# A change to a kernel

A Trainium2 kernel in Tile. Each change is traced through the code before it is run; then its result is given, and at the end why.

## The inputs

From the reference program:

~~~python
D_MODEL = 2048
BATCH = 1
SEQ = 256
DEPTH = 1
HEAD_DIM = 128
A_HEADS = 4
MOBA_BLOCK = 256
MOBA_TOPK = 3
MOBA_Q_CHUNK = 64
B_HEADS = 4
FOX_Q_BLOCK = 128
CONV_CH = 512
CONV_WIDTH = 31
D_Q_HEADS = 8
D_KV_HEADS = 2
D_HEAD_DIM = 64
WINDOW = 128
N_BUCKETS = 32
MAX_DISTANCE = 1024
N_BIAS_HEADS = A_HEADS + D_Q_HEADS
N_BRANCHES = 4
D_FF = -(-8 * D_MODEL // (3 * 256)) * 256
RMS_EPS = 1e-6
LN_EPS = 1e-5
A_W = A_HEADS * HEAD_DIM
B_W = B_HEADS * HEAD_DIM
D_QW = D_Q_HEADS * D_HEAD_DIM
D_KVW = D_KV_HEADS * D_HEAD_DIM
IN_SPLITS = (A_W, A_W, A_W, B_W, B_W, B_W, B_HEADS, 2 * CONV_CH, D_QW, D_KVW, D_KVW, N_BRANCHES * D_MODEL)
IN_OFFSETS = tuple(int(v) for v in np.cumsum(IN_SPLITS)[:-1])
IN_W = int(sum(IN_SPLITS))
kernel_name = 'hybrid_gated_moba_fox_conformer_swa'
_drawn_inputs = setup_inputs
def setup_inputs(seed: int = 0) -> dict:
    key = jax.random.key(seed)
    ks = jax.random.split(key, 24)
    d = D_MODEL
    return {
        'x': _normal(ks[0], (BATCH, SEQ, d), 1.0),
        'c': _normal(ks[1], (BATCH, d), 1.0),
        'rel_bias': _normal(ks[2], (N_BUCKETS, N_BIAS_HEADS), 0.5),
        'w_mod': _normal(ks[3], (DEPTH, d, 6 * d), 0.5 * d ** -0.5),
        'b_mod': _normal(ks[4], (DEPTH, 6 * d), 0.02),
        'mix_norm_pre': 1.0 + _normal(ks[5], (DEPTH, d), 0.05),
        'mix_norm_post': 1.0 + _normal(ks[6], (DEPTH, d), 0.05),
        'w_in': _normal(ks[7], (DEPTH, d, IN_W), d ** -0.5),
        'fox_bias': jax.random.uniform(ks[8], (DEPTH, B_HEADS), jnp.float32, minval=1.0, maxval=4.0),
        'conv_w': _normal(ks[9], (DEPTH, CONV_WIDTH, CONV_CH), CONV_WIDTH ** -0.5),
        'conv_b': _normal(ks[10], (DEPTH, CONV_CH), 0.02),
        'conv_ln_g': 1.0 + _normal(ks[11], (DEPTH, CONV_CH), 0.05),
        'conv_ln_b': _normal(ks[12], (DEPTH, CONV_CH), 0.02),
        'sinks': _normal(ks[13], (DEPTH, D_Q_HEADS), 1.0),
        'w_branch_a': _normal(ks[14], (DEPTH, A_W, d), A_W ** -0.5),
        'w_branch_b': _normal(ks[15], (DEPTH, B_W, d), B_W ** -0.5),
        'w_branch_c': _normal(ks[16], (DEPTH, CONV_CH, d), CONV_CH ** -0.5),
        'w_branch_d': _normal(ks[17], (DEPTH, D_QW, d), D_QW ** -0.5),
        'w_out': _normal(ks[18], (DEPTH, d, d), d ** -0.5),
        'ffn_norm_pre': 1.0 + _normal(ks[19], (DEPTH, d), 0.05),
        'ffn_norm_post': 1.0 + _normal(ks[20], (DEPTH, d), 0.05),
        'w_ffn_gate': _normal(ks[21], (DEPTH, d, D_FF), d ** -0.5),
        'w_ffn_up': _normal(ks[22], (DEPTH, d, D_FF), d ** -0.5),
        'w_ffn_down': _normal(ks[23], (DEPTH, D_FF, d), D_FF ** -0.5),
    }
def setup_inputs(seed=0):
    import zlib
    import numpy as np
    out = dict(_drawn_inputs(seed))
    spreads = {}
    factors = {'mix_norm_pre': 3.018,
     'mix_norm_post': 3.629,
     'conv_b': 7.81,
     'conv_ln_g': 5.115,
     'conv_ln_b': 27.658,
     'sinks': 22.089,
     'ffn_norm_pre': 2.962,
     'ffn_norm_post': 4.12}
    for name, (base, spread) in spreads.items():
        noise = np.random.default_rng([zlib.crc32(name.encode()), seed]).standard_normal(out[name].shape)
        drawn = base * np.exp(spread * noise) if base else spread * noise
        out[name] = __import__('jax').numpy.asarray(drawn.astype(out[name].dtype))
    for name, factor in factors.items():
        out[name] = (out[name] * factor).astype(out[name].dtype)
    return out
~~~

## The kernel

This version passes the check below.

~~~python
from contextlib import ExitStack
import numpy as np
import concourse.bass as bass
import concourse.bacc as bacc
import concourse.tile as tile
from concourse import mybir
from concourse.bass_utils import run_bass_kernel_spmd
F32 = mybir.dt.float32
F32R = mybir.dt.float32r
AF = mybir.ActivationFunctionType
ALU = mybir.AluOpType
PSUM = bass.MemoryType.PSUM
DRAM = bass.MemoryType.DRAM
P = 128
T = 256
D = 2048
KD = D // P
FF = 5632
KF = FF // P
NF = FF // 512
RMS_EPS = 1e-6
LN_EPS = 1e-5
TAPS = 31
NEG = -3.0e38
NRAW = 4
NSPLIT = 5
NSLOT = 30
STAGES = ((0, 2), (2, 4), (4, 6), (6, 10), (10, 16))
EARLY_GATES = 4
LAG = 2
LEAD = 2
HOP = 3
MLEAD = 1
MAXBG = 2
BUDGET = 1.0
CUT = 0
F_FIRST = 4
F_EARLY = 14
POOL_BACK = 28
POOL_EVERY = 2
ORDER = (2, 0, 1, 3)
PROJ = ("cg", "ca", "dkv", "aq", "ak", "av", "bq", "bk", "bv", "dq")
def _tiles(w):
    k, n = w.shape
    return np.ascontiguousarray(w.reshape(k // P, P, n // 512, 512).transpose(2, 1, 0, 3))
def _cols(v):
    return np.ascontiguousarray(v.reshape(-1, P).T)
def layout(i):
    w_in = np.asarray(i["w_in"])[0]
    off = np.cumsum([0, 512, 512, 512, 512, 512, 512, 4, 1024, 512, 128, 128])
    aq, ak, av, bq, bk, bv, bf, cu, dq, dk, dv, gl = off.tolist()
    hp = np.concatenate([np.concatenate([np.arange(64) + 64 * c, np.arange(64) + 64 * (c + 4)]) for c in range(4)])
    a = {}
    starts = {"cg": cu + 512, "ca": cu, "aq": aq, "ak": ak, "av": av, "bq": bq, "bk": bk, "bv": bv}
    mats = []
    for n in PROJ:
        if n == "dkv":
            continue
        cols = dq + hp if n == "dq" else np.arange(starts[n], starts[n] + 512)
        mats.append(w_in[:, cols])
    for b in ORDER:
        for j in range(4):
            s = gl + 2048 * b + 512 * j
            mats.append(w_in[:, s:s + 512])
    a["w_in"] = np.ascontiguousarray(np.stack(mats).reshape(25, KD, P, 512).transpose(0, 2, 1, 3))
    kv = np.concatenate([np.arange(dk, dk + 128), np.arange(dv, dv + 128), np.arange(bf, bf + 4)])
    a["w_kv"] = np.ascontiguousarray(w_in[:, kv].reshape(KD, P, 260).transpose(1, 0, 2))
    br = [np.asarray(i["w_branch_" + n])[0] for n in "abc"] + [np.asarray(i["w_branch_d"])[0][hp]]
    a["w_br"] = np.stack([_tiles(w) for w in br])
    a["w_out"] = _tiles(np.asarray(i["w_out"])[0])
    a["w_gate"] = _tiles(np.asarray(i["w_ffn_gate"])[0])
    a["w_up"] = _tiles(np.asarray(i["w_ffn_up"])[0])
    a["w_down"] = _tiles(np.asarray(i["w_ffn_down"])[0])
    a["w_mod"] = np.ascontiguousarray(np.asarray(i["w_mod"])[0].T).reshape(96, P, 1, D)
    a["x"] = np.ascontiguousarray(np.asarray(i["x"])[0])
    a["c"] = np.ascontiguousarray(np.asarray(i["c"]).reshape(1, D))
    names = ("b_mod", "mix_norm_pre", "ffn_norm_pre", "mix_norm_post", "ffn_norm_post", "conv_b", "conv_ln_g", "conv_ln_b")
    cols = [_cols(np.asarray(i[n])[0]) for n in names]
    cols.append(np.asarray(i["conv_w"])[0].reshape(TAPS, 4, P).transpose(2, 1, 0).reshape(P, 4 * TAPS))
    a["cols"] = np.ascontiguousarray(np.concatenate(cols, axis=1))
    a["sinks"] = np.ascontiguousarray(np.asarray(i["sinks"])).reshape(1, 8)
    a["fox_b"] = np.ascontiguousarray(np.asarray(i["fox_bias"])).reshape(1, 4)
    a["rel_bias"] = np.ascontiguousarray(np.asarray(i["rel_bias"]))
    f = np.float32
    a["k_ident"] = np.eye(P, dtype=f)
    a["k_tri"] = np.triu(np.ones((P, P), f))
    a["k_sel"] = np.repeat(np.eye(4, dtype=f)[:, :, None], T, axis=2).reshape(4, 1024)
    dist = 255 - np.arange(384)
    limits = np.array([16, 21, 27, 35, 46, 59, 77, 99, 128, 166, 216])
    dd = np.maximum(dist, 0)
    bucket = np.where(dd < 16, dd, 15 + (dd[:, None] >= limits).sum(1))
    hot = np.zeros((32, 384), f)
    hot[bucket, np.arange(384)] = 1.0
    mask = np.zeros((13, 384), f)
    mask[:, dist < 0] = NEG
    mask[4:12, dist >= 128] = NEG
    a["k_hot"] = hot
    a["k_mask"] = mask
    return a
class Kernel:
    def __init__(self, ctx, tc, a, out):
        self.tc, self.nc, self.a, self.out = tc, tc.nc, a, out
        pool = lambda name, bufs, **k: ctx.enter_context(tc.tile_pool(name=name, bufs=bufs, **k))
        self.const = pool("const", 1)
        self.rawp = pool("rawp", NRAW)
        self.splitp = pool("splitp", NSPLIT)
        self.slotp = pool("slotp", NSLOT)
        self.hrp = pool("hrp", 2)
        self.statp = pool("statp", 15)
        self.accp = pool("accp", 2, space=PSUM)
        self.smallp = pool("smallp", 4, space=PSUM)
        self.dramp = pool("dramp", 1, space=DRAM)
        self.count = 0
        self.units, self.subs = [], []
        self.ahead, self.nxt = 0, 0
        self.bg, self.queue = [], []
        ctx.enter_context(tc.manual_schedule())
    def name(self, s):
        self.count += 1
        return f"{s}_{self.count}"
    def slot(self, dt=F32):
        return self.slotp.tile([P, 1024], dt, name=self.name("slot"), tag="slot")
    def small(self):
        return self.smallp.tile([P, 512], F32, name=self.name("ps"), tag="ps")
    def stat(self, n):
        return self.statp.tile([P, n], F32, name=self.name("st"), tag="st")
    def fixed(self, n, dt=F32):
        return self.const.tile([P, n], dt, name=self.name("cst"))
    def const_in(self, key, eng=None):
        src = self.a[key]
        t = self.const.tile(list(src.shape), F32, name="in_" + key)
        (eng or self.nc.gpsimd).dma_start(t, src)
        return t
    def row_in(self, dst, src, n):
        self.nc.gpsimd.dma_start(dst, bass.AP(tensor=src.tensor, offset=src.offset, ap=[[0, P], [1, n]]))
    def unit(self, ap, nk, n):
        self.units.append({"ap": ap, "n": nk * n, "subs": 0})
        return len(self.units) - 1
    def gemm(self, w, k0, k1, n, lhs, post, tail=0, head=0, spare=0):
        state = {}
        subs = []
        for ka in range(k0, k1, 4):
            kb = min(ka + 4, k1)
            u = self.unit(w[:, ka:kb], kb - ka, n)
            for k in range(ka, kb, 2):
                self.units[u]["subs"] += 1
                subs.append({"kind": "w", "u": u, "off": (k - ka) * n, "n": n, "k": k, "ts": (0, 1), "spare": False})
        self.subs += subs
        last = len(subs) - 1
        groups = [subs[:head]] if head else []
        groups += [[x] for x in subs[head:len(subs) - tail]]
        groups += [subs[-tail:]] if tail else []
        for x in subs[:spare]:
            x["spare"] = True
        for g in groups:
            g[0]["events"] = ev = []
            order = [(0, 1)] if len(g) == 1 else [(0,), (1,)]
            for ts in order:
                for x in g:
                    ev.append(self.event(x, ts, state, k0, k1, n, lhs, post, x is subs[-1]))
    def event(self, s, ts, state, k0, k1, n, lhs, post, last):
        def run():
            self.gemm_pe(s, ts, state, k0, k1, n, lhs)
            if last:
                post(state["acc"], ts)
            if 1 in ts:
                s["wh"] = s["wl"] = None
                self.ahead -= not s["spare"]
        return run
    def gemm_pe(self, s, ts, state, k0, k1, n, lhs):
        nc = self.nc
        k = s["k"]
        if k == k0 and 0 in ts:
            state["acc"] = self.accp.tile([P, 2, 512], F32, name=self.name("acc"), tag="acc")
        acc = state["acc"]
        wh = s["wh"].rearrange("p (k n) -> p k n", k=2)
        wl = s["wl"].rearrange("p (k n) -> p k n", k=2)
        for i in range(2):
            xh, xl = lhs(k + i)
            for t in ts:
                for m, (x, w) in enumerate(((xh, wh), (xh, wl), (xl, wh))):
                    nc.tensor.matmul(acc[:, t, :n], lhsT=x[:, t * P:(t + 1) * P], rhs=w[:, i, :],
                                     start=(k + i == k0 and m == 0), stop=(k + i == k1 - 1 and m == 2))
    def mod(self, idx, tail, first=False):
        u = self.unit(self.a["w_mod"][idx], 1, D)
        self.units[u]["subs"] = 1
        self.subs.append({"kind": "m", "u": u, "idx": idx, "tail": tail, "first": first})
    def load(self, u):
        if u < len(self.units):
            d = self.units[u]
            raw = self.rawp.tile([P, 2048], F32, name=self.name("raw"), tag="raw")
            src = d["ap"].rearrange("p k n -> p (k n)")
            self.nc.sync.dma_start(raw[:, :d["n"]], src)
            d["raw"], d["left"] = raw, d["subs"]
    def split(self, q):
        if q >= len(self.subs):
            return
        nc, s = self.nc, self.subs[q]
        d = self.units[s["u"]]
        raw = d["raw"]
        if s["kind"] == "m":
            nc.vector.tensor_tensor_reduce(raw, raw, self.c_act, scale=1.0, scalar=0.0, op0=ALU.mult, op1=ALU.add,
                                           accum_out=self.mcol[:, s["idx"]:s["idx"] + 1])
            if s["first"]:
                for _ in range(2):
                    self.nxt += 1
                    self.split(self.nxt)
            if s["tail"]:
                s["tail"]()
        else:
            n = 2 * s["n"]
            if s["spare"]:
                wh, wl = self.slot(F32R), self.slot(F32R)
            else:
                wh = self.splitp.tile([P, 1024], F32R, name=self.name("wh"), tag="wh")
                wl = self.splitp.tile([P, 1024], F32R, name=self.name("wl"), tag="wl")
                self.ahead += 1
            r = raw[:, s["off"]:s["off"] + n]
            nc.scalar.activation(wh[:, :n], r, AF.Copy)
            eng = nc.gpsimd if s.get("pool") else nc.vector
            eng.tensor_tensor(wl[:, :n], r, wh[:, :n].bitcast(F32), op=ALU.subtract)
            s["wh"], s["wl"] = wh[:, :n], wl[:, :n]
        d["left"] -= 1
        if d["left"] == 0:
            self.load(s["u"] + NRAW)
    def first_loads(self):
        for u in range(1, NRAW):
            self.load(u)
    def drive(self):
        for q, s in enumerate(self.subs):
            if s["kind"] == "m":
                self.fill()
                continue
            for ev in s.get("events", ()):
                self.fill()
                self.step()
                ev()
            if "post" in s:
                s["post"]()
        while self.bg or self.queue:
            self.step()
    def fill(self):
        while self.nxt < len(self.subs):
            s = self.subs[self.nxt]
            if s["kind"] == "w" and not s["spare"] and self.ahead >= NSPLIT:
                return
            self.split(self.nxt)
            self.nxt += 1
    def spawn(self, g, wait=0):
        self.bg.append([g, wait])
    def step(self):
        spent = 0.0
        while self.queue and sum(len(i) > 2 for i in self.bg) < MAXBG:
            self.bg.append([self.queue.pop(0), 0, True])
        for item in list(self.bg):
            if item[1] > 0:
                item[1] -= 1
                continue
            if spent >= BUDGET:
                continue
            try:
                item[1], cost = next(item[0])
                item[1] -= 1
                spent += cost
            except StopIteration:
                self.bg.remove(item)
    def hilo(self, hi, lo, src, scale=None):
        nc = self.nc
        if scale is None:
            nc.scalar.activation(hi, src, AF.Copy)
            nc.vector.tensor_tensor(lo, src, hi.bitcast(F32), op=ALU.subtract)
        else:
            nc.scalar.activation(hi, src, AF.Copy, scale=scale)
            nc.vector.scalar_tensor_tensor(lo, src, scale, hi.bitcast(F32), op0=ALU.mult, op1=ALU.subtract)
    def rstd(self, sums, width, eps):
        nc = self.nc
        n = sums.shape[-1]
        r = self.stat(1)
        if n > 1:
            nc.vector.reduce_sum(r, sums, axis=mybir.AxisListType.X)
        else:
            nc.vector.tensor_copy(r, sums)
        nc.vector.tensor_scalar(r, r, 1.0 / width, eps, op0=ALU.mult, op1=ALU.add)
        nc.scalar.activation(r, r, AF.Sqrt)
        o = self.stat(1)
        nc.vector.reciprocal(o, r)
        return o
    def setup(self):
        nc = self.nc
        row = self.slot()
        rows = [row, self.slot()]
        for h in range(2):
            nc.sync.dma_start(rows[h][0:1], self.a["c"][:, h * 1024:(h + 1) * 1024])
        self.load(0)
        self.x = {}
        for t in range(2):
            for h in range(2):
                s = self.slot()
                nc.sync.dma_start(s, self.a["x"][t * P:(t + 1) * P, h * 1024:(h + 1) * 1024])
                self.x[t, h] = s
        self.ident = self.const_in("k_ident", nc.scalar)
        cols = self.const_in("cols", nc.scalar)
        at = 0
        for n, w in (("b_mod", 96), ("norm_m", KD), ("norm_f", KD), ("post_m", KD), ("post_f", KD),
                     ("conv_b", 4), ("conv_ln_g", 4), ("conv_ln_b", 4), ("conv_w", 4 * TAPS)):
            setattr(self, n, cols[:, at:at + w])
            at += w
        for n in ("m", "f"):
            setattr(self, "A_" + n, self.fixed(KD))
            setattr(self, "B_" + n, self.fixed(KD))
        self.mcol = self.fixed(96)
        self.ones = self.fixed(P)
        nc.vector.memset(self.ones, 1.0)
        self.c_act = self.fixed(D)
        for h in range(4):
            ps = self.small()
            nc.tensor.matmul(ps, lhsT=self.ones[0:1, :], rhs=rows[h // 2][0:1, (h % 2) * 512:(h % 2) * 512 + 512],
                             start=True, stop=True)
            nc.scalar.activation(self.c_act[:, h * 512:(h + 1) * 512], ps, AF.Silu)
    def setup_late(self):
        nc = self.nc
        self.sinks = self.fixed(8)
        self.row_in(self.sinks, self.a["sinks"], 8)
        self.fox_b = self.fixed(4)
        self.row_in(self.fox_b, self.a["fox_b"], 4)
        self.ln_eps = self.fixed(1)
        nc.vector.memset(self.ln_eps, LN_EPS)
        tab = self.slot()
        nc.vector.memset(tab[:32, :13], 0.0)
        nc.gpsimd.dma_start(tab[:32, :12], self.a["rel_bias"])
        nc.gpsimd.dma_start(tab[:32, 512:896], self.a["k_hot"])
        mask = self.slot()
        nc.gpsimd.dma_start(mask[:13, :384], self.a["k_mask"])
        yield 8, 0.0
        ps = self.small()
        nc.tensor.matmul(ps[:13, :384], lhsT=tab[:32, :13], rhs=tab[:32, 512:896], start=True, stop=True)
        yield 1, 0.0
        nc.vector.tensor_tensor(mask[:13, 512:896], ps[:13, :384], mask[:13, :384], op=ALU.add)
        self.rvec = self.dramp.tile([13, 384], F32, name="rvec")
        nc.gpsimd.dma_start(self.rvec, mask[:13, 512:896])
    def bias_tile(self, h0, n):
        s = self.slot()
        v = s[:, :n * 256].rearrange("p (h k) -> p h k", h=n)
        r = self.rvec[:, :]
        self.nc.gpsimd.dma_start(v, bass.AP(tensor=r.tensor, offset=r.offset + h0 * 384, ap=[[1, P], [384, n], [1, 256]]))
        return v
    def sumsq(self, srcs):
        n = len(srcs)
        st = self.stat(n)
        for i, s in enumerate(srcs):
            junk = self.small()
            w = s.shape[-1]
            self.nc.scalar.activation(junk[:, :w], s, AF.Square, accum_out=st[:, i:i + 1])
        return st
    def x_to_xnT(self):
        nc = self.nc
        self.split(self.nxt)
        self.nxt += 1
        xn, self.xnT = {}, [self.slot().rearrange("p (c t) -> p c t", c=4) for _ in range(4)]
        for t in range(2):
            st = self.sumsq([self.x[t, h][:, s * 512:(s + 1) * 512] for h in range(2) for s in range(2)])
            r = self.rstd(st, D, RMS_EPS)
            for h in range(2):
                nc.vector.tensor_scalar(self.x[t, h], self.x[t, h], r, None, op0=ALU.mult)
        for p in range(8):
            ps = self.small().rearrange("p (c t) -> p c t", c=2)
            for c in range(2):
                k = 2 * p + c
                for t in range(2):
                    nc.tensor.transpose(ps[:, c, t * P:(t + 1) * P],
                                        self.x[t, k // 8][:, (k % 8) * P:(k % 8 + 1) * P], self.ident)
            nc.scalar.activation(self.xnT[p // 2][:, (p % 2) * 2:(p % 2) * 2 + 2], ps, AF.Copy)
        self.x = {}
    def mod_chunk(self, n, k):
        nc = self.nc
        sh, sc = (k, KD + k) if n == "m" else (3 * KD + k, 4 * KD + k)
        A, B = getattr(self, "A_" + n)[:, k:k + 1], getattr(self, "B_" + n)[:, k:k + 1]
        v = self.stat(1)
        nc.vector.tensor_scalar(v, self.mcol[:, sc:sc + 1], self.b_mod[:, sc:sc + 1], 1.0, op0=ALU.add, op1=ALU.add)
        nc.vector.tensor_tensor(A, v, getattr(self, "norm_" + n)[:, k:k + 1], op=ALU.mult)
        nc.vector.tensor_tensor(B, self.mcol[:, sh:sh + 1], self.b_mod[:, sh:sh + 1], op=ALU.add)
        if n == "f":
            return
        if k % 4 == 0:
            self.hT.append(tuple(self.slot(F32R).rearrange("p (c t) -> p c t", c=4) for _ in range(2)))
        if k % 2 == 0:
            self.hraw = self.hrp.tile([P, 2, T], F32, name=self.name("hr"), tag="hr")
        nc.vector.tensor_scalar(self.hraw[:, k % 2], self.xnT[k // 4][:, k % 4], A, B, op0=ALU.mult, op1=ALU.add)
        if k % 2:
            hi, lo = self.hT[k // 4]
            o = k % 4 - 1
            self.hilo(hi[:, o:o + 2], lo[:, o:o + 2], self.hraw)
        if k % 4 == 3:
            self.xnT[k // 4] = None
    def lhs_h(self, k):
        hi, lo = self.hT[k // 4]
        return hi[:, k % 4], lo[:, k % 4]
    def proj_post(self, name, n, first, last):
        def post(acc, ts):
            nc = self.nc
            v = acc[:, :, :n]
            if first:
                self.part[name] = self.slot()[:, :2 * n].rearrange("p (t n) -> p t n", t=2)
                if last and name[0] == "g":
                    nc.scalar.activation(self.part[name], v, AF.Tanh, scale=0.5)
                else:
                    nc.scalar.activation(self.part[name], v, AF.Copy)
            else:
                tmp = self.slot()[:, :2 * n].rearrange("p (t n) -> p t n", t=2)
                nc.scalar.activation(tmp, v, AF.Copy)
                nc.gpsimd.tensor_tensor(self.part[name], self.part[name], tmp, op=ALU.add)
                if last and name[0] == "g":
                    nc.scalar.activation(self.part[name], self.part[name], AF.Tanh, scale=0.5)
            if last:
                self.done_proj(name)
        return post
    def done_proj(self, name):
        self.ready.add(name)
        for key, need, fn in self.waiting[:]:
            if need <= self.ready:
                self.waiting.remove((key, need, fn))
                self.queue.append(fn())
    def conv(self):
        nc = self.nc
        g, a = self.part.pop("cg"), self.part.pop("ca")
        nc.scalar.activation(g, g, AF.Tanh, scale=0.5)
        yield 1, 0.0
        for t in range(2):
            nc.vector.scalar_tensor_tensor(a[:, t], g[:, t], 1.0, a[:, t], op0=ALU.add, op1=ALU.mult)
        g = None
        pads = [self.slot()[:, :572].rearrange("p (c t) -> p c t", c=2) for _ in range(2)]
        for h in pads:
            nc.vector.memset(h[:, :, 0:30], 0.0)
        yield HOP, 1.2
        for i in range(2):
            ps = self.small().rearrange("p (c t) -> p c t", c=2)
            for c in range(2):
                for t in range(2):
                    k = 2 * i + c
                    nc.tensor.transpose(ps[:, c, t * P:(t + 1) * P], a[:, t, k * P:(k + 1) * P], self.ident)
            yield 1, 0.0
            nc.scalar.activation(pads[i][:, :, 30:286], ps, AF.Copy, scale=0.5)
        a = None
        yield 1, 0.0
        out = self.slot().rearrange("p (c t) -> p c t", c=4)
        n = 0
        for j in range(TAPS):
            for c in range(4):
                src = pads[c // 2][:, c % 2, j:j + T]
                w = self.conv_w[:, c * TAPS + j:c * TAPS + j + 1]
                if j == 0:
                    nc.vector.tensor_scalar(out[:, c], src, w, self.conv_b[:, c:c + 1], op0=ALU.mult, op1=ALU.add)
                else:
                    nc.vector.scalar_tensor_tensor(out[:, c], src, w, out[:, c], op0=ALU.mult, op1=ALU.add)
                n += 1
                if n % 4 == 0:
                    yield 1, 1.6
        pads = None
        yield HOP, 0.1
        ps = self.small()
        for c in range(4):
            nc.tensor.matmul(ps[:, :T], lhsT=self.ones, rhs=out[:, c], start=(c == 0), stop=(c == 3))
        yield 1, 0.0
        sq = self.slot().rearrange("p (c t) -> p c t", c=4)
        for c in range(4):
            nc.vector.scalar_tensor_tensor(out[:, c], ps[:, :T], -1.0 / 512, out[:, c], op0=ALU.mult, op1=ALU.add)
            nc.scalar.activation(sq[:, c], out[:, c], AF.Square)
            if c == 1:
                yield 1, 0.7
        yield HOP, 0.7
        ps = self.small()
        for c in range(4):
            nc.tensor.matmul(ps[:, :T], lhsT=self.ones, rhs=sq[:, c], start=(c == 0), stop=(c == 3))
        yield 1, 0.0
        r = sq[:, 0]
        nc.scalar.activation(r, ps[:, :T], AF.Sqrt, scale=1.0 / 512, bias=self.ln_eps)
        nc.vector.reciprocal(sq[:, 1], r)
        yield 1, 0.4
        for c in range(4):
            nc.vector.tensor_tensor(out[:, c], out[:, c], sq[:, 1], op=ALU.mult)
            nc.scalar.activation(out[:, c], out[:, c], AF.Silu, scale=self.conv_ln_g[:, c:c + 1],
                                 bias=self.conv_ln_b[:, c:c + 1])
            if c % 2:
                yield 1, 0.7
        hi, lo = (self.slot(F32R).rearrange("p (c t) -> p c t", c=4) for _ in range(2))
        for c in range(0, 4, 2):
            self.hilo(hi[:, c:c + 2], lo[:, c:c + 2], out[:, c:c + 2])
            yield HOP, 0.6
        self.branch[2] = (hi, lo)
    def flip(self, v):
        step, size = v.ap[-1]
        return bass.AP(tensor=v.tensor, offset=v.offset + (size - 1) * step, ap=list(v.ap)[:-1] + [[-step, size]])
    def feature_major(self, src, n, scale, flip=False):
        nc = self.nc
        dst = self.slot()[:, :n * T].rearrange("p (c t) -> p c t", c=n)
        for c0 in range(0, n, 2):
            m = min(2, n - c0)
            ps = self.small()[:, :m * T].rearrange("p (c t) -> p c t", c=m)
            for c in range(m):
                for t in range(2):
                    nc.tensor.transpose(ps[:, c, t * P:(t + 1) * P], src[:, t, (c0 + c) * P:(c0 + c + 1) * P], self.ident)
            yield 1, 0.0
            if flip:
                nc.scalar.activation(dst[:, c0:c0 + m].rearrange("p c (t q) -> p (c t) q", t=2),
                                     self.flip(ps.rearrange("p c (t q) -> p (c t) q", t=2)), AF.Copy, scale=scale)
            else:
                nc.scalar.activation(dst[:, c0:c0 + m], ps, AF.Copy, scale=scale)
        yield HOP, 0.0
        return dst
    def softmax_probs(self, heads, logits, bias, sink):
        nc = self.nc
        res = {}
        for t in (1, 0):
            L = 256 if t else 128
            pr = self.slot()[:, :4 * L].rearrange("p (h k) -> p h k", h=4)
            mx, sm = self.stat(4), self.stat(4)
            per = 2 if t else 4
            for h0 in range(0, 4, per):
                ps = self.small()[:, :per * L].rearrange("p (h k) -> p h k", h=per)
                for h in range(per):
                    logits(ps[:, h], h0 + h, t, L)
                yield 1, 0.0
                for h in range(per):
                    b = bias(h0 + h)
                    nc.vector.tensor_tensor_reduce(pr[:, h0 + h], ps[:, h], b[:, 256 - L:], scale=1.0, scalar=NEG,
                                                   op0=ALU.add, op1=ALU.max, accum_out=mx[:, h0 + h:h0 + h + 1])
                    if h % 2:
                        yield 1, 0.7
            nm = self.stat(4)
            if sink is not None:
                nc.vector.tensor_tensor(mx, mx, sink, op=ALU.max)
                es = self.stat(4)
                nc.vector.tensor_tensor(es, sink, mx, op=ALU.subtract)
            nc.vector.tensor_scalar(nm, mx, -1.0, None, op0=ALU.mult)
            for h in range(4):
                nc.scalar.activation(pr[:, h], pr[:, h], AF.Exp, bias=nm[:, h:h + 1], accum_out=sm[:, h:h + 1])
            if sink is not None:
                nc.scalar.activation(es, es, AF.Exp)
            yield 1, 0.1
            if sink is not None:
                nc.vector.tensor_tensor(sm, sm, es, op=ALU.add)
            rs = self.stat(4)
            nc.vector.reciprocal(rs, sm)
            for h in range(4):
                nc.vector.tensor_scalar(pr[:, h], pr[:, h], rs[:, h:h + 1], None, op0=ALU.mult)
            yield 1, 0.9
            res[t] = pr
        yield HOP, 0.0
        pt0 = self.slot().rearrange("p (h q) -> p h q", h=4)
        pt1 = self.slot()[:, :512].rearrange("p (h q) -> p h q", h=4)
        for h0 in (0, 2):
            ps = self.small().rearrange("p (h q) -> p h q", h=2)
            for h in range(2):
                nc.tensor.transpose(ps[:, h, :P], res[0][:, h0 + h, :], self.ident)
                nc.tensor.transpose(ps[:, h, P:], res[1][:, h0 + h, :P], self.ident)
            yield 1, 0.0
            nc.scalar.activation(pt0[:, h0:h0 + 2].rearrange("p h (t q) -> p (h t) q", t=2),
                                 self.flip(ps.rearrange("p h (t q) -> p (h t) q", t=2)), AF.Copy)
        ps = self.small().rearrange("p (h q) -> p h q", h=4)
        for h in range(4):
            nc.tensor.transpose(ps[:, h], res[1][:, h, P:], self.ident)
        yield 1, 0.0
        nc.scalar.activation(pt1, self.flip(ps), AF.Copy)
        yield HOP, 0.0
        return pt0, pt1
    def values(self, ps, h, vsrc, c0, n, pt, b):
        nc = self.nc
        pt0, pt1 = pt
        v = lambda s: vsrc[:, s, c0:c0 + n]
        nc.tensor.matmul(ps[b:b + n, :P], lhsT=v(0), rhs=pt0[:, h, :P], start=True, stop=True)
        nc.tensor.matmul(ps[b:b + n, P:], lhsT=v(0), rhs=pt0[:, h, P:], start=True, stop=False)
        nc.tensor.matmul(ps[b:b + n, P:], lhsT=v(1), rhs=pt1[:, h], start=False, stop=True)
    def branch_out(self, i, emit):
        hi, lo = (self.slot(F32R).rearrange("p (c t) -> p c t", c=4) for _ in range(2))
        for c0 in (0, 2):
            ps = self.small().rearrange("p (c t) -> p c t", c=2)
            for c in range(2):
                emit(ps[:, c], c0 + c)
            yield 1, 0.0
            self.hilo(hi[:, c0:c0 + 2], lo[:, c0:c0 + 2], ps)
            yield 1, 0.6
        yield HOP, 0.0
        self.branch[i] = (hi, lo)
    def attn_a(self):
        nc = self.nc
        bias = self.bias_tile(0, 4)
        qT = yield from self.feature_major(self.part.pop("aq"), 4, P ** -0.5, True)
        kT = yield from self.feature_major(self.part.pop("ak"), 4, 1.0)
        def logits(ps, h, t, L):
            nc.tensor.matmul(ps, lhsT=qT[:, h, t * P:(t + 1) * P], rhs=kT[:, h, :L], start=True, stop=True)
        pt = yield from self.softmax_probs(4, logits, lambda h: bias[:, h], None)
        v = self.part.pop("av")
        yield from self.branch_out(0, lambda ps, h: self.values(ps, h, v, h * P, P, pt, 0))
    def attn_b(self):
        nc = self.nc
        kv = self.part["dkv"]
        z = self.stat(8).rearrange("p (t h) -> p t h", t=2)
        u = self.stat(8).rearrange("p (t h) -> p t h", t=2)
        w = self.stat(8).rearrange("p (t h) -> p t h", t=2)
        for t in range(2):
            nc.vector.tensor_tensor(z[:, t], kv[:, t, 256:260], self.fox_b, op=ALU.add)
        nc.vector.tensor_scalar(u, z, -1.0, None, op0=ALU.mult)
        nc.vector.tensor_tensor(u, u, z, op=ALU.max)
        nc.scalar.activation(u, u, AF.Exp, scale=-1.0)
        nc.scalar.activation(w, u, AF.Ln, bias=1.0)
        nc.vector.tensor_scalar(z, z, 0.0, None, op0=ALU.min)
        nc.vector.tensor_tensor(z, z, w, op=ALU.subtract)
        cs = self.slot()
        ss = self.slot()
        sel = ss[:4].rearrange("p (h t) -> p h t", h=4)
        nc.gpsimd.dma_start(ss[:4], self.a["k_sel"])
        tri = cs[:, 512:512 + P]
        nc.gpsimd.dma_start(tri, self.a["k_tri"])
        bias = self.bias_tile(12, 1)
        yield HOP, 0.8
        ps = self.small()
        nc.tensor.matmul(ps[:4, :P], lhsT=z[:, 0], rhs=tri, start=True, stop=True)
        nc.tensor.matmul(ps[:4, P:T], lhsT=z[:, 0], rhs=self.ones, start=True, stop=False)
        nc.tensor.matmul(ps[:4, P:T], lhsT=z[:, 1], rhs=tri, start=False, stop=True)
        yield 1, 0.0
        cum, neg = cs[:4, :T], cs[:4, T:2 * T]
        nc.scalar.activation(cum.rearrange("p (t q) -> p t q", t=2),
                             self.flip(ps[:4, :T].rearrange("p (t q) -> p t q", t=2)), AF.Copy)
        nc.scalar.activation(neg, ps[:4, :T], AF.Copy, scale=-1.0)
        qT = yield from self.feature_major(self.part.pop("bq"), 4, P ** -0.5, True)
        kT = yield from self.feature_major(self.part.pop("bk"), 4, 1.0)
        def logits(ps, h, t, L):
            nc.tensor.matmul(ps, lhsT=qT[:, h, t * P:(t + 1) * P], rhs=kT[:, h, :L], start=True, stop=False)
            nc.tensor.matmul(ps, lhsT=sel[:, h, :P], rhs=neg[:, :L], start=False, stop=False)
            nc.tensor.matmul(ps, lhsT=cum[:, t * P:(t + 1) * P], rhs=sel[:, h, :L], start=False, stop=True)
        pt = yield from self.softmax_probs(4, logits, lambda h: bias[:, 0], None)
        v = self.part.pop("bv")
        yield from self.branch_out(1, lambda ps, h: self.values(ps, h, v, h * P, P, pt, 0))
    def attn_d(self):
        nc = self.nc
        kv = self.part.pop("dkv")
        qT = yield from self.feature_major(self.part.pop("dq"), 4, 64 ** -0.5, True)
        kT = yield from self.feature_major(kv, 1, 1.0)
        pts = []
        for g in range(2):
            bias = self.bias_tile(4 + 4 * g, 4)
            yield 1, 0.0
            def logits(ps, h, t, L):
                nc.tensor.matmul(ps, lhsT=qT[64 * g:64 * g + 64, h, t * P:(t + 1) * P],
                                 rhs=kT[64 * g:64 * g + 64, 0, :L], start=True, stop=True)
            pt = yield from self.softmax_probs(4, logits, lambda h: bias[:, h], self.sinks[:, 4 * g:4 * g + 4])
            pts.append(pt)
        def emit(ps, c):
            for g in range(2):
                self.values(ps, c, kv, P + 64 * g, 64, pts[g], 64 * g)
        yield from self.branch_out(3, emit)
    def y_post(self, j, n, i):
        def post(acc, ts):
            nc = self.nc
            g = self.part.pop(f"g{j}{i}")
            if n == 0:
                self.y[j] = self.slot().rearrange("p (t n) -> p t n", t=2)
                for t in range(2):
                    nc.vector.scalar_tensor_tensor(self.y[j][:, t], g[:, t], 1.0, acc[:, t], op0=ALU.add, op1=ALU.mult)
                return
            for t in range(2):
                nc.vector.scalar_tensor_tensor(g[:, t], g[:, t], 1.0, acc[:, t], op0=ALU.add, op1=ALU.mult)
            for t in range(2):
                nc.vector.tensor_tensor(self.y[j][:, t], self.y[j][:, t], g[:, t], op=ALU.add)
            if n == 3:
                self.spawn(self.to_lhs(self.y.pop(j), self.yT, 0.5), LEAD)
        return post
    def to_lhs(self, src, dst, scale):
        nc = self.nc
        hi, lo = (self.slot(F32R).rearrange("p (c t) -> p c t", c=4) for _ in range(2))
        dst.append((hi, lo))
        for c0 in (0, 2):
            ps = self.small().rearrange("p (c t) -> p c t", c=2)
            for c in range(2):
                for t in range(2):
                    nc.tensor.transpose(ps[:, c, t * P:(t + 1) * P], src[:, t, (c0 + c) * P:(c0 + c + 1) * P], self.ident)
            yield 1, 0.0
            self.hilo(hi[:, c0:c0 + 2], lo[:, c0:c0 + 2], ps, scale)
            yield 1, 0.6
    def gt_tail(self, n, k):
        nc = self.nc
        idx = (2 if n == "m" else 5) * KD + k
        v = self.stat(1)
        nc.vector.tensor_scalar(v, self.mcol[:, idx:idx + 1], self.b_mod[:, idx:idx + 1],
                                getattr(self, "post_" + n)[:, k:k + 1], op0=ALU.add, op1=ALU.mult)
        if k % 4 == 0:
            self.diag = self.hrp.tile([P, 4, P], F32, name=self.name("hr"), tag="hr")
        nc.vector.tensor_scalar(self.diag[:, k % 4], self.ident, v, None, op0=ALU.mult)
        if k % 8 == 0:
            self.gg[n].append(self.slot())
        if k % 4 == 3:
            self.spawn(self.gt_rows(self.gg[n][k // 8][:, (k % 8 - 3) * P:(k % 8 + 1) * P], self.diag), 5)
    def gt_rows(self, dst, diag):
        nc = self.nc
        ps = self.small()
        for i in range(4):
            nc.tensor.matmul(ps[:, i * P:(i + 1) * P], lhsT=self.ones, rhs=diag[:, i], start=True, stop=True)
        yield 1, 0.0
        nc.scalar.activation(dst, ps, AF.Copy)
    def norm_post(self, n, j):
        def post(acc, ts):
            nc = self.nc
            if j == 0:
                self.zs = [self.statp.tile([P, 4], F32, name=self.name("zs"), tag="zs") for _ in range(2)]
                self.zg = {}
                self.dummy = self.stat(1)
                nc.scalar.activation(self.dummy, self.ones[:, 0:1], AF.Sqrt)
            for t in ts:
                if j % 2 == 0:
                    self.zg[t, j // 2] = self.slot()
                junk = self.small()
                nc.scalar.activation(junk, acc[:, t], AF.Square, accum_out=self.zs[t][:, j:j + 1])
                nc.vector.tensor_tensor(self.zg[t, j // 2][:, (j % 2) * 512:(j % 2) * 512 + 512], acc[:, t],
                                        self.gg[n][j // 2][:, (j % 2) * 512:(j % 2) * 512 + 512], op=ALU.mult)
            if j == 3:
                if 1 in ts:
                    self.gg[n] = []
                for t in ts:
                    if n == "m":
                        self.residual_m(t)
                    else:
                        self.residual_f(t)
        return post
    def prefetch_x(self):
        self.xr = {}
        for t in range(2):
            for h in range(2):
                s = self.slot()
                self.nc.gpsimd.dma_start(s, self.a["x"][t * P:(t + 1) * P, h * 1024:(h + 1) * 1024])
                self.xr[t, h] = s
    def residual_m(self, t):
        nc = self.nc
        if t == 0:
            self.x2 = self.dramp.tile([T, D], F32, name="x2")
            self.xn = {}
        else:
            self.yT = []
            self.hT = [tuple(self.slot(F32R).rearrange("p (c t) -> p c t", c=4) for _ in range(2)) for _ in range(4)]
            self.hT_half(0, 0)
            self.hT_half(0, 1)
        r = self.rstd(self.zs[t], D, RMS_EPS)
        st = self.stat(2)
        for h in range(2):
            z, x = self.zg.pop((t, h)), self.xr[t, h]
            nc.vector.scalar_tensor_tensor(x, z, r, x, op0=ALU.mult, op1=ALU.add)
            nc.scalar.activation(z, x, AF.Square, accum_out=st[:, h:h + 1])
            self.xn[t, h] = z
        r2 = self.rstd(st, D, RMS_EPS)
        for h in range(2):
            nc.vector.tensor_scalar(self.xn[t, h], self.xr[t, h], r2, None, op0=ALU.mult)
            nc.gpsimd.dma_start(self.x2[t * P:(t + 1) * P, h * 1024:(h + 1) * 1024], self.xr.pop((t, h)))
    def hT_half(self, t, h):
        nc = self.nc
        for c in (2 * h, 2 * h + 1):
            ps = self.small().rearrange("p (c t) -> p c t", c=4)
            raw = self.hrp.tile([P, 4, P], F32, name=self.name("hr"), tag="hr")
            for i in range(4):
                k = 4 * c + i
                nc.tensor.transpose(ps[:, i], self.xn[t, h][:, (k % 8) * P:(k % 8 + 1) * P], self.ident)
            for i in range(4):
                k = 4 * c + i
                nc.vector.tensor_scalar(raw[:, i], ps[:, i], self.A_f[:, k:k + 1], self.B_f[:, k:k + 1],
                                        op0=ALU.mult, op1=ALU.add)
            hi, lo = self.hT[c]
            self.hilo(hi[:, :, t * P:(t + 1) * P], lo[:, :, t * P:(t + 1) * P], raw)
        self.xn.pop((t, h))
    def residual_f(self, t):
        nc = self.nc
        if t:
            self.uT = []
        r = self.rstd(self.zs[t], D, RMS_EPS)
        for h in range(2):
            z, x = self.zg.pop((t, h)), self.xr.pop((t, h))
            for q in range(2):
                v = slice(q * 512, q * 512 + 512)
                nc.vector.scalar_tensor_tensor(x[:, v], z[:, v], r, x[:, v], op0=ALU.mult, op1=ALU.add)
                nc.sync.dma_start(self.out[t * P:(t + 1) * P, h * 1024 + q * 512:h * 1024 + q * 512 + 512], x[:, v])
    def prefetch_x2(self):
        self.xr = {}
        for t in range(2):
            for h in range(2):
                s = self.slot()
                self.nc.gpsimd.dma_start(s, self.x2[t * P:(t + 1) * P, h * 1024:(h + 1) * 1024])
                self.xr[t, h] = s
    def ffn_gate_post(self, f):
        def post(acc, ts):
            self.silu = self.slot().rearrange("p (t n) -> p t n", t=2)
            self.nc.scalar.activation(self.silu, acc, AF.Silu)
        return post
    def ffn_up_post(self, f):
        def post(acc, ts):
            u, self.silu = self.silu, None
            for t in range(2):
                self.nc.vector.tensor_tensor(u[:, t], u[:, t], acc[:, t], op=ALU.mult)
            if f == NF - 1:
                self.hT = []
            self.spawn(self.to_lhs(u, self.uT, None), LEAD)
        return post
    def lhs_f(self, k):
        if k == 0:
            self.first_k += 1
            if self.first_k == 2:
                self.hT_half(1, 0)
                self.hT_half(1, 1)
        return self.lhs_h(k)
    def lhs_of(self, attr):
        def lhs(k):
            hi, lo = getattr(self, attr)[k // 4]
            return hi[:, k % 4], lo[:, k % 4]
        return lhs
    def plan(self):
        a = self.a
        self.hT, self.part, self.ready = [], {}, set()
        self.first_k = 0
        self.branch, self.y, self.yT, self.uT = {}, {}, [], []
        self.gg = {"m": [], "f": []}
        self.waiting = [("c", {"cg", "ca"}, self.conv), ("a", {"aq", "ak", "av"}, self.attn_a),
                        ("b", {"bq", "bk", "bv", "dkv"}, self.attn_b),
                        ("d", {"dq", "dkv", "bv"}, self.attn_d)]
        widx = {}
        for n in PROJ:
            if n != "dkv":
                widx[n] = len(widx)
        names = list(PROJ)
        gates = [f"g{j}{b}" for b in ORDER for j in range(4)]
        for n in gates:
            widx[n] = len(widx)
        def w_tile(n, k0, k1, first, last):
            width = 260 if n == "dkv" else 512
            w = a["w_kv"] if n == "dkv" else a["w_in"][widx[n]]
            self.gemm(w, k0, k1, width, self.lhs_h, self.proj_post(n, width, first, last))
        def m_chunk(n, k, first=False):
            sh, sc = (k, KD + k) if n == "m" else (3 * KD + k, 4 * KD + k)
            self.mod(sc, None)
            self.mod(sh, lambda: self.mod_chunk(n, k), first)
        def gt(n, k):
            self.mod((2 if n == "m" else 5) * KD + k, lambda: self.gt_tail(n, k))
        def mix(ws, ms, lead=0):
            groups_w, groups_m = [], []
            for lst, fns in ((groups_w, ws), (groups_m, ms)):
                for fn in fns:
                    n0, u0 = len(self.subs), len(self.units)
                    fn()
                    by = {}
                    for s in self.subs[n0:]:
                        by.setdefault(s["u"], []).append(s)
                    lst += [(self.units[u], by[u]) for u in sorted(by)]
                    del self.subs[n0:]
                    del self.units[u0:]
            W, M = max(len(groups_w) - lead, 1), len(groups_m)
            mi = 0
            for wi in range(len(groups_w)):
                self.place(groups_w[wi])
                while mi < M and mi * W < (wi + 1) * M:
                    self.place(groups_m[mi])
                    mi += 1
            while mi < M:
                self.place(groups_m[mi])
                mi += 1
        group = names + gates[:EARLY_GATES]
        for k in range(*STAGES[0]):
            m_chunk("m", k, k == STAGES[0][1] - 1)
        for si, (k0, k1) in enumerate(STAGES):
            nxt = STAGES[si + 1] if si + 1 < len(STAGES) else (0, 0)
            ws = [lambda n=n: w_tile(n, k0, k1, k0 == 0, k1 == KD) for n in group]
            ms = [lambda k=k: m_chunk("m", k) for k in range(*nxt)]
            if not ms:
                ms = [lambda k=k: m_chunk("f", k) for k in range(F_FIRST)]
            mix(ws, ms, MLEAD)
        pool0 = len(self.subs) - POOL_BACK
        def full(n):
            return lambda: w_tile(n, 0, KD, True, True)
        def y_tile(n, j):
            def lhs(k):
                i = ORDER[n]
                while i not in self.branch:
                    self.step()
                hi, lo = self.branch[i]
                return hi[:, k], lo[:, k]
            return lambda: self.gemm(a["w_br"][ORDER[n], j], 0, 4, 512, lhs, self.y_post(j, n, ORDER[n]))
        seq = [full(n) for n in gates[EARLY_GATES:]]
        for n in range(3):
            for j in range(4):
                seq.insert(min(LAG + 8 * n + 2 * j, len(seq)), y_tile(n, j))
        mix(seq[:CUT], [])
        mix(seq[CUT:], [lambda k=k: m_chunk("f", k) for k in range(F_FIRST, F_EARLY)] + [lambda k=k: gt("m", k) for k in range(KD)])
        mix([y_tile(3, j) for j in range(4)], [])
        lhs_y = self.lhs_of("yT")
        def out_tile(n):
            self.gemm(a["w_out"][n], 0, KD, 512, lhs_y, self.norm_post("m", n), tail=4 * (n == 3))
            if n == 1:
                self.subs[-1]["post"] = self.prefetch_x
        mix([lambda n=n: out_tile(n) for n in range(4)], [lambda k=k: m_chunk("f", k) for k in range(F_EARLY, KD)], 5)
        self.pool_range(pool0, len(self.subs))
        def ffn(f):
            self.gemm(a["w_gate"][f], 0, KD, 512, self.lhs_f if f == 0 else self.lhs_h, self.ffn_gate_post(f),
                      head=4 * (f == 0), spare=4 * (f == 0))
            self.gemm(a["w_up"][f], 0, KD, 512, self.lhs_h, self.ffn_up_post(f))
        ffn(0)
        mix([lambda f=f: ffn(f) for f in range(1, 8)], [lambda k=k: gt("f", k) for k in range(KD)])
        for f in range(8, NF):
            ffn(f)
        lhs_u = self.lhs_of("uT")
        def down(n):
            self.gemm(a["w_down"][n], 0, KF, 512, lhs_u, self.norm_post("f", n), tail=4 * (n == 3))
        for n in range(4):
            down(n)
        self.subs[-12]["post"] = self.prefetch_x2
    def pool_range(self, a, b):
        w = [s for s in self.subs[a:b] if s["kind"] == "w"]
        for s in w[::POOL_EVERY]:
            s["pool"] = True
    def place(self, g):
        u, subs = g
        self.units.append(u)
        for s in subs:
            s["u"] = len(self.units) - 1
            self.subs.append(s)
def build(tc, a, out):
    with ExitStack() as ctx:
        k = Kernel(ctx, tc, a, out)
        k.plan()
        k.setup()
        k.first_loads()
        k.x_to_xnT()
        k.spawn(k.setup_late(), 4)
        k.drive()
def kernel(**inputs):
    arrays = layout(inputs)
    nc = bacc.Bacc("TRN2", target_bir_lowering=False, num_devices=1)
    feeds, a = {}, {}
    for n, v in arrays.items():
        feeds[f"in_{n}_dram"] = v
        a[n] = nc.dram_tensor(f"in_{n}_dram", v.shape, mybir.dt.from_np(v.dtype), kind="ExternalInput").ap()
    out = nc.dram_tensor("out_0_dram", (T, D), F32, kind="ExternalOutput").ap()
    with tile.TileContext(nc) as tc:
        build(tc, a, out)
    r = run_bass_kernel_spmd(nc, [feeds], core_ids=[0])
    return r.results[0]["out_0_dram"].reshape(1, T, D)
~~~

## The check

Each version is built for the chip and then run in the instruction-level simulator with its race detector on. The run must end, and the outputs must be finite and agree with the reference within bounds. A version can fail by a data race, a semaphore race, a deadlock, NaN or inf, wrong values, a read of memory that it has not written, or a refusal by the build. The simulator fills memory that was never written with NaN and refuses most reads of bytes that still belong to an earlier tile. Tile gives a tile its slot at its first write; tiles of one tag take their slots in the order in which the code first writes them, while other ready work may be reordered; a deadlock over slots is found when the kernel is built.

## Change 1, to the kernel above

~~~diff
--- before.py
+++ after.py
@@ -26,7 +26,7 @@
 NSPLIT = 5
 NSLOT = 30
 STAGES = ((0, 2), (2, 4), (4, 6), (6, 10), (10, 16))
-EARLY_GATES = 4
+EARLY_GATES = 7
 LAG = 2
 LEAD = 2
 HOP = 3
~~~

### Trace

1. The diff has one hunk. `EARLY_GATES = 4` becomes 7. It touches `group = names + gates[:EARLY_GATES]` (14 tiles become 17), `seq = [full(n) for n in gates[EARLY_GATES:]]` (12 become 9) and, through these, the lifetimes of tiles of tag "slot" (`NSLOT = 30`). No shape, PSUM pool or semaphore is edited.

2. Are the gate names and weights still right? `gates` runs g02,g12,g22,g32,g00,g10,g20,g30,g01,... and `widx` covers all of them, independent of the constant. The early ones are now g02 to g32, g00, g10, g20. In `proj_post` the staged path applies `AF.Tanh` after the last add, as it does for the four present ones. Values stay the same.

3. Is a gate popped before it exists? The inserts at `LAG + 8 * n + 2 * j` give F0 F1 Y00 F2 Y01 F3 Y02 F4 Y03 F5 Y10 F6 Y11 F7 Y12 F8 Y13 Y20 Y21 Y22 Y23, with F0=g30, F1=g01, F4=g31, F5 to F8=g03 to g33. Y13 needs g30 (F0) and Y20 needs g01 (F1). All are ready, so no KeyError.

4. Stages: each early gate holds one slot from its stage-0 post until its y tile. In stage (6,10) the worst moment has `xnT` 1, `hT` 8, parts 17: 26, plus one `tmp`, 27. This fits, so the early stages close.

5. Last stage, three events per tile: 51 events (42 before). `conv` enters after event 6. Its 31 tap yields cost 1.6 against `BUDGET` 1.0, so `attn_a`, queued after event 18, first runs near event 45. `conv` ends near event 63; `attn_b` then takes the free background place. `attn_a` needs about 37 steps, so it ends near 82.

6. Live slots near event 71, counting from first write to last access:
   - `hT` 8, needed by every remaining full gate;
   - conv `hi`,`lo` 2, read until Y03;
   - gates and y: seven early, F0 at 59, F1 at 67; Y00 swaps g02 for `y[0]`: 9;
   - bk, bv, dq, dkv 4, bq or its `qT` 1, av 1;
   - `attn_a`: two `pr`, `pt0`, `pt1` 4;
   - `attn_b`: `cs`, `ss`, bias 3.

   The sum is 32, against 30 slots. With four early gates the same moment has F0 to F2 finished, hence 7 in the gate line and a sum of 30. That agrees with the passing constant and shows the pool was full.

7. Could this first excess drain by itself? The blocked write is a ScalarE copy such as `pt0`. The transposes that finish with `pr` run on TensorE and may go ahead into the four `small` banks, so one or two slots may return. This place alone is not certain to lock, since event counts are approximate.

8. A later place, near event 107 after F5: `hT` 8, gates plus y 13 (7 + 6, each n=0 y replacing a gate), `gg` about 1, branch 0 pair 2, branch 1 pair 2, and `attn_d` with dkv, `qT`, `kT`, two `pr` and two `pt`: 7. The sum is about 33. Formerly the gate line was at most 10, giving about 30.

9. What could free a slot there? `hT` ends only after F8, whose posts write new slots behind the blocked one, as tiles of one tag are first written in code order. The branch 0 pair ends at Y13, after F8. Early gates end at their y tiles, also later. ScalarE also makes the `wh` copies; `tc.manual_schedule()` keeps each engine to the written order, so a ScalarE write stuck on a slot stops the weight splits, and TensorE runs dry after `NSPLIT` sub-tiles. The holders then wait on work behind the blocked write.

10. Other faults: PSUM tags and the raw and split pools keep their order and depth; `pool_range` uses `pool0`, counted from the list itself; SBUF bytes do not change, because the slot pool is still 30 tiles. No unwritten read appears, since every part is written by its first stage.

11. Weighing: values and names close. The slot pool, already at its limit with four early gates, must carry up to three more long-lived tiles while two attention generators run, and the releases lie behind the blocked writes. The forecast is a slot deadlock found at the build; the remaining doubt is the approximate event timing and the drain in step 7.

Verdict before the run: it deadlocks (chance of passing: 10 in 100).

### Result

The version deadlocked.

~~~text
DeadlockException: Deadlock detected!
Tile slot_897_4429 (needed by I-4516, InstActivation from kernel.py::563) is waiting for a slot of tag 'slot' of pool 'slotp' (bufs=30); all of that tag's slots are held by slot_125_488, slot_152_601, slot_157_622, slot_162_643, slot_167_664, slot_172_677, slot_173_678, slot_303_1235, slot_304_1236, slot_403_1694, slot_404_1695, slot_50_221, slot_51_222, slot_725_3528, slot_726_3529, slot_735_3592, slot_776_3801, slot_790_3862, slot_815_3992, slot_816_3993, slot_826_4064, slot_837_4115, slot_855_4206, slot_874_4328, slot_878_4340, slot_87_337, slot_886_4383, slot_896_4428, slot_899_4435, slot_ [cut]
Tile raw_921_4554 (needed by I-4555, InstDMACopy from kernel.py::193) is waiting for a slot of tag 'raw' of pool 'rawp' (bufs=4); all of that tag's slots are held by raw_893_4410, raw_902_4453, raw_904_4460, raw_915_4514.
If the tiles on a line above must be live at the same time, raise bufs= for their tag or give some of them another tag.
  line 936, in kernel: with tile.TileContext(nc) as tc:
~~~

## Trying a fix

Recounting `name` calls makes `slot_897` the `pt1` of `attn_b`, near step 95, between steps 6 and 8 of the trace. Listed holders are `hT` 8; conv pair `slot_725`, `slot_726`; branch-0 pair `slot_815`, `slot_816`; `dkv`, `bv`; four early gates (`slot_152` to `slot_167`); F0 to F3; three `y`; `pt0`; `attn_d`'s `qT`, `kT`, bias. That is 29; the cut one is likely `attn_d`'s `pr`. Gates plus `y` make 11, because `EARLY_GATES = 7` kept the old interleave. The conv pair waits for Y03, behind F4. `raw_921` waits in turn on weight splits behind the stuck ScalarE write. SBUF is nearly full, so the y tiles must come sooner: Y00 to Y03 before F0, then one per full gate.

~~~diff
--- before.py
+++ after.py
@@ -28,5 +28,5 @@
 STAGES = ((0, 2), (2, 4), (4, 6), (6, 10), (10, 16))
 EARLY_GATES = 7
-LAG = 2
+LAG = -3
 LEAD = 2
 HOP = 3
@@ -882,5 +882,5 @@
         for n in range(3):
             for j in range(4):
-                seq.insert(min(LAG + 8 * n + 2 * j, len(seq)), y_tile(n, j))
+                seq.insert(min(max(j, LAG + 8 * n + 2 * j), len(seq)), y_tile(n, j))
         mix(seq[:CUT], [])
         mix(seq[CUT:], [lambda k=k: m_chunk("f", k) for k in range(F_FIRST, F_EARLY)] + [lambda k=k: gt("m", k) for k in range(KD)])
~~~

The order becomes Y00 to Y03, F0, Y10, F1, Y11 and so on, ending Y23, F8; each gate precedes its y tile. Gates plus `y` then stay at 8 or fewer, and the conv pair ends near step 70. The recount peaks at about 30 there, with `y[3]` replacing its gate, and near 28 later. Y00 now forces about eleven background steps inside one event, which is the main risk; `lhs` already supports that. Chance of passing: 85 in 100.

The patched version passed the check.

The run confirms that the whole check passes with seven early gates; it was not run on a chip. It does not confirm the recounted peaks, about 30 and near 28, or either hunk alone. The patch cures the fault for the check; Y00 now steps `conv` to its end before any full gate follows. `LAG` stays tied to `EARLY_GATES` by hand.

## Why change 1 failed

The rule, given with the check, is that tiles of one tag are first written in the order in which the code writes them. With `tc.manual_schedule()` also holding each engine to the written order, a full tag locks when every release it still needs waits for the blocked first write or for work behind it.

An early gate holds its slot from its first-stage post to its `y_post`, and the n == 0 post only trades it for `self.y[j]`. After r full gates, before any n=1 tile, gates plus y number the early gates plus r.

Before the change that sum began at 4, so the same interleave held three slots fewer at equal r, which protected these lines.

On a chip. The build stops while the instructions are being ordered, so no program exists and nothing reaches a chip.

The trace in hindsight. The forecast was right, by the right cause: steps 8 and 9 put long-lived gates into `slotp` with the releases behind the blocked write.

Step 6's "shows the pool was full", repeated in step 11 as "already at its limit with four early gates", does not follow. A passing build shows only that the order could be completed; the sum of 30 rests on estimated event times.

Step 8's moment, after F5, is too late: the recounted names put the lock before Y03. Step 7's doubt about its own place was sound, since the moment near event 71 was passed without locking.

To carry over. When a change makes tiles of a shared Tile tag live longer, count the tiles held from first write to last reader, and check whether those readers stand behind a first write that finds every slot of the tag held. If they do, moving the readers earlier can cure it.
